# Expert-phase row fetch loop and the output-row gathers: one fetch loop with a substitute for its last trip, and early gathers for two token tiles only

A Trainium2 kernel in raw Bass, reviewed for correctness before it was run.

## The reference

~~~python
import math
import jax, jax.numpy as jnp
from jax import lax
import numpy as np
D_MODEL = 2048
BATCH = 1
SEQ = 128
DEPTH = 1
DEC_BATCH = 1
DEC_SEQ = 256
PAST_LEN = 128
GRID_W = 64
D_MIX = D_MODEL
GLA_WIDTH = D_MIX // 2
GLA_HEADS = 4
GLA_DV = GLA_WIDTH // GLA_HEADS
GLA_DK = GLA_DV // 2
GLA_KDIM = GLA_HEADS * GLA_DK
GLA_RANK = 16
GLA_TAU = 16.0
GLA_CHUNK = 64
HY_WIDTH = D_MIX - GLA_WIDTH
HY_ORDER = 2
HY_SHORT = 3
HY_BANDS = 16
HY_PE_DIM = 1 + 2 * HY_BANDS
HY_FILTER_HIDDEN = 64
HY_TARGET = 1e-2
HY_FAST_PCT = 0.3
HY_SLOW_PCT = 1.5
N_GROUPS = 4
EXP_PER_GROUP = 4
N_EXPERTS = N_GROUPS * EXP_PER_GROUP
TOP_K_IN_GROUP = 2
D_EXPERT = D_MODEL // 4
N_IN_COLS = 2 * GLA_KDIM + 2 * GLA_WIDTH + 2 * GLA_RANK + (HY_ORDER + 1) * HY_WIDTH
EPS = 1e-6
kernel_name = 'hybrid_gla_hyena_hmoe_diffusion_step'
def _rmsnorm(x, g):
    xf = x.astype(jnp.float32)
    y = xf * lax.rsqrt(jnp.mean(xf * xf, axis=-1, keepdims=True) + EPS)
    return (y * g.astype(jnp.float32)).astype(x.dtype)
def _gla_chunked(q, k, v, log_a, s0):
    B, L, H, DK = q.shape
    DV = v.shape[-1]
    C = GLA_CHUNK
    NC = L // C
    q = q.reshape(B, NC, C, H, DK)
    k = k.reshape(B, NC, C, H, DK)
    v = v.reshape(B, NC, C, H, DV)
    b = jnp.cumsum(log_a.reshape(B, NC, C, H, DK), axis=2)
    b_last = b[:, :, -1]
    q_t = q * jnp.exp(b)
    k_t = k * jnp.exp(-b)
    mask = jnp.tril(jnp.ones((C, C), dtype=bool))
    att = jnp.einsum('bnihk,bnjhk->bnhij', q_t, k_t)
    att = jnp.where(mask, att, 0.0)
    o_intra = jnp.einsum('bnhij,bnjhv->bnihv', att, v)
    k_s = k * jnp.exp(b_last[:, :, None] - b)
    upd = jnp.einsum('bnjhk,bnjhv->bnhkv', k_s, v)
    decay = jnp.exp(b_last)
    def step(S, inp):
        d, u = inp
        return d[..., None] * S + u, S
    s_final, s_in = lax.scan(step, s0, (jnp.moveaxis(decay, 1, 0), jnp.moveaxis(upd, 1, 0)))
    s_in = jnp.moveaxis(s_in, 0, 1)
    o_inter = jnp.einsum('bnihk,bnhkv->bnihv', q_t, s_in)
    return (o_intra + o_inter).reshape(B, L, H, DV), s_final
def _short_conv(u, w, b, n_seg):
    B, L, C = u.shape
    seg = L // n_seg
    pad = HY_SHORT // 2
    us = jnp.pad(u.reshape(B, n_seg, seg, C), ((0, 0), (0, 0), (pad, pad), (0, 0)))
    y = sum(us[:, :, j:j + seg] * w[j] for j in range(HY_SHORT)) + b
    return y.reshape(B, L, C)
def _hyena_filters(L, w1, b1, w2, b2, w3, freq):
    f32 = jnp.float32
    t = jnp.arange(L, dtype=f32)
    t01 = t / max(L - 1, 1)
    ang = 2.0 * math.pi * t / L
    bands = jnp.linspace(1e-4, HY_BANDS - 1, HY_BANDS, dtype=f32)
    pe = jnp.concatenate([t01[:, None], jnp.cos(ang[:, None] * bands), -jnp.sin(ang[:, None] * bands)], axis=-1)
    fr = freq.astype(f32)
    hdn = jnp.sin(fr * (pe @ w1.astype(f32) + b1.astype(f32)))
    hdn = jnp.sin(fr * (hdn @ w2.astype(f32) + b2.astype(f32)))
    filt = (hdn @ w3.astype(f32)).reshape(L, 2, HY_ORDER, HY_WIDTH)
    deltas = jnp.abs(jnp.linspace(math.log(HY_TARGET) / HY_SLOW_PCT, math.log(HY_TARGET) / HY_FAST_PCT, HY_WIDTH, dtype=f32))
    filt = filt * jnp.exp(-t01[:, None] * deltas)[:, None, None, :]
    filt = filt / jnp.sum(jnp.abs(filt), axis=(0, 1), keepdims=True)
    full = jnp.concatenate([filt[:, 0], jnp.zeros((1, HY_ORDER, HY_WIDTH), f32), jnp.flip(filt[1:, 1], axis=0)], axis=0)
    return jnp.fft.rfft(full, axis=0)
def _mixer(h, s0_f, s0_b, n_seg, l, p):
    B, L, _ = h.shape
    f32 = jnp.float32
    proj = h @ p['w_in'][l]
    sizes = (GLA_KDIM, GLA_KDIM, GLA_WIDTH, GLA_WIDTH, GLA_RANK, GLA_RANK, (HY_ORDER + 1) * HY_WIDTH)
    q, k, v, g, lr_f, lr_b, u_hy = jnp.split(proj, np.cumsum(sizes)[:-1].tolist(), axis=-1)
    q = q.astype(f32).reshape(B, L, GLA_HEADS, GLA_DK) * (GLA_DK ** -0.5)
    k = k.astype(f32).reshape(B, L, GLA_HEADS, GLA_DK)
    v = v.astype(f32).reshape(B, L, GLA_HEADS, GLA_DV)
    la_f = jax.nn.log_sigmoid((lr_f @ p['w_dec_f'][l] + p['b_dec_f'][l]).astype(f32)).reshape(B, L, GLA_HEADS, GLA_DK) / GLA_TAU
    la_b = jax.nn.log_sigmoid((lr_b @ p['w_dec_b'][l] + p['b_dec_b'][l]).astype(f32)).reshape(B, L, GLA_HEADS, GLA_DK) / GLA_TAU
    o_f, s_f = _gla_chunked(q, k, v, la_f, s0_f.astype(f32))
    o_b, s_b = _gla_chunked(jnp.flip(q, 1), jnp.flip(k, 1), jnp.flip(v, 1), jnp.flip(la_b, 1), s0_b.astype(f32))
    o = _rmsnorm(o_f + jnp.flip(o_b, 1), p['g_gla'][l]).reshape(B, L, GLA_WIDTH)
    y_gla = (o * jax.nn.silu(g.astype(f32))).astype(h.dtype)
    u_hy = _short_conv(u_hy, p['hy_conv_w'][l], p['hy_conv_b'][l], n_seg)
    parts = jnp.split(u_hy.astype(f32), HY_ORDER + 1, axis=-1)
    filt_f = _hyena_filters(L, p['hy_w1'][l], p['hy_b1'][l], p['hy_w2'][l], p['hy_b2'][l], p['hy_w3'][l], p['hy_freq'][l])
    z = parts[0]
    for n in range(HY_ORDER):
        conv = jnp.fft.irfft(jnp.fft.rfft(z, n=2 * L, axis=1) * filt_f[None, :, n], n=2 * L, axis=1)[:, :L]
        z = parts[n + 1] * (conv + p['hy_bias'][l, n].astype(f32) * z)
    y_hy = _rmsnorm(z, p['g_hy'][l]).astype(h.dtype)
    y = jnp.concatenate([y_gla, y_hy], axis=-1) @ p['w_out'][l]
    return y, s_f, s_b
def _moe(h, l, p):
    B, L, D = h.shape
    f32 = jnp.float32
    t = h.reshape(B * L, D)
    lg = (t @ p['w_router_grp'][l] + p['b_router_grp'][l]).astype(f32)
    pg = jax.nn.softmax(lg, axis=-1)
    grp = jnp.argmax(lg, axis=-1)
    p_grp = jnp.take_along_axis(pg, grp[:, None], axis=1)[:, 0]
    le = (t @ p['w_router_exp'][l] + p['b_router_exp'][l]).astype(f32).reshape(-1, N_GROUPS, EXP_PER_GROUP)
    le_sel = jnp.take_along_axis(le, grp[:, None, None], axis=1)[:, 0]
    top_v, top_i = lax.top_k(jax.nn.softmax(le_sel, axis=-1), TOP_K_IN_GROUP)
    top_v = top_v / jnp.sum(top_v, axis=-1, keepdims=True)
    ids = grp[:, None] * EXP_PER_GROUP + top_i
    gates = jnp.sum(jax.nn.one_hot(ids, N_EXPERTS, dtype=f32) * (p_grp[:, None] * top_v)[..., None], axis=1)
    out = jnp.zeros((B * L, D), f32)
    for e in range(N_EXPERTS):
        he = jax.nn.silu(t @ p['w_exp_gate'][l, e]) * (t @ p['w_exp_up'][l, e])
        out = out + gates[:, e:e + 1] * (he @ p['w_exp_down'][l, e]).astype(f32)
    return out.reshape(B, L, D).astype(h.dtype)
def _layer(x, cond, s0_f, s0_b, n_seg, l, p):
    mod = jax.nn.silu(cond) @ p['w_ada'][l] + p['b_ada'][l]
    sh1, sc1, gt1, sh2, sc2, gt2 = jnp.split(mod[:, None, :], 6, axis=-1)
    h = _rmsnorm(x, p['g_pre_mix'][l]) * (1.0 + sc1) + sh1
    y, s_f, s_b = _mixer(h, s0_f, s0_b, n_seg, l, p)
    x = x + gt1 * _rmsnorm(y, p['g_post_mix'][l])
    h = _rmsnorm(x, p['g_pre_ffn'][l]) * (1.0 + sc2) + sh2
    y = _moe(h, l, p)
    x = x + gt2 * _rmsnorm(y, p['g_post_ffn'][l])
    return x, s_f, s_b
def setup_inputs(seed: int = 0) -> dict:
    key = jax.random.key(seed)
    ks = iter(jax.random.split(key, 48))
    def nrm(shape, scale):
        return jax.random.normal(next(ks), shape, jnp.float32) * scale
    def gain(shape):
        return 1.0 + nrm(shape, 0.05)
    D = D_MODEL
    return {
        'x_prompt': nrm((BATCH, SEQ, D), 1.0),
        'x_sample': nrm((DEC_BATCH, DEC_SEQ, D), 1.0),
        'c': nrm((DEC_BATCH, D), 1.0),
        'state_gla_fwd': nrm((DEC_BATCH, DEPTH, GLA_HEADS, GLA_DK, GLA_DV), 1.0),
        'state_gla_bwd': nrm((DEC_BATCH, DEPTH, GLA_HEADS, GLA_DK, GLA_DV), 1.0),
        'c_ctx': nrm((D,), 1.0),
        'w_ada': nrm((DEPTH, D, 6 * D), 0.5 * D ** -0.5),
        'b_ada': nrm((DEPTH, 6 * D), 0.02),
        'g_pre_mix': gain((DEPTH, D)),
        'g_post_mix': gain((DEPTH, D)),
        'g_pre_ffn': gain((DEPTH, D)),
        'g_post_ffn': gain((DEPTH, D)),
        'w_in': nrm((DEPTH, D, N_IN_COLS), D ** -0.5),
        'w_dec_f': nrm((DEPTH, GLA_RANK, GLA_KDIM), GLA_RANK ** -0.5),
        'b_dec_f': nrm((DEPTH, GLA_KDIM), 0.1),
        'w_dec_b': nrm((DEPTH, GLA_RANK, GLA_KDIM), GLA_RANK ** -0.5),
        'b_dec_b': nrm((DEPTH, GLA_KDIM), 0.1),
        'g_gla': gain((DEPTH, GLA_DV)),
        'hy_conv_w': nrm((DEPTH, HY_SHORT, (HY_ORDER + 1) * HY_WIDTH), HY_SHORT ** -0.5),
        'hy_conv_b': nrm((DEPTH, (HY_ORDER + 1) * HY_WIDTH), 0.02),
        'hy_w1': nrm((DEPTH, HY_PE_DIM, HY_FILTER_HIDDEN), HY_PE_DIM ** -0.5),
        'hy_b1': nrm((DEPTH, HY_FILTER_HIDDEN), 0.1),
        'hy_w2': nrm((DEPTH, HY_FILTER_HIDDEN, HY_FILTER_HIDDEN), HY_FILTER_HIDDEN ** -0.5),
        'hy_b2': nrm((DEPTH, HY_FILTER_HIDDEN), 0.1),
        'hy_w3': nrm((DEPTH, HY_FILTER_HIDDEN, 2 * HY_ORDER * HY_WIDTH), HY_FILTER_HIDDEN ** -0.5),
        'hy_freq': gain((DEPTH, HY_FILTER_HIDDEN)),
        'hy_bias': nrm((DEPTH, HY_ORDER, HY_WIDTH), 0.1),
        'g_hy': gain((DEPTH, HY_WIDTH)),
        'w_out': nrm((DEPTH, D_MIX, D), D_MIX ** -0.5),
        'w_router_grp': nrm((DEPTH, D, N_GROUPS), D ** -0.5),
        'b_router_grp': nrm((DEPTH, N_GROUPS), 0.01),
        'w_router_exp': nrm((DEPTH, D, N_EXPERTS), D ** -0.5),
        'b_router_exp': nrm((DEPTH, N_EXPERTS), 0.01),
        'w_exp_gate': nrm((DEPTH, N_EXPERTS, D, D_EXPERT), D ** -0.5),
        'w_exp_up': nrm((DEPTH, N_EXPERTS, D, D_EXPERT), D ** -0.5),
        'w_exp_down': nrm((DEPTH, N_EXPERTS, D_EXPERT, D), D_EXPERT ** -0.5),
    }
def reference(x_prompt, x_sample, c, state_gla_fwd, state_gla_bwd, c_ctx, w_ada, b_ada,
              g_pre_mix, g_post_mix, g_pre_ffn, g_post_ffn, w_in, w_dec_f, b_dec_f, w_dec_b, b_dec_b,
              g_gla, hy_conv_w, hy_conv_b, hy_w1, hy_b1, hy_w2, hy_b2, hy_w3, hy_freq, hy_bias, g_hy,
              w_out, w_router_grp, b_router_grp, w_router_exp, b_router_exp, w_exp_gate, w_exp_up, w_exp_down):
    p = dict(w_ada=w_ada, b_ada=b_ada, g_pre_mix=g_pre_mix, g_post_mix=g_post_mix, g_pre_ffn=g_pre_ffn,
             g_post_ffn=g_post_ffn, w_in=w_in, w_dec_f=w_dec_f, b_dec_f=b_dec_f, w_dec_b=w_dec_b, b_dec_b=b_dec_b,
             g_gla=g_gla, hy_conv_w=hy_conv_w, hy_conv_b=hy_conv_b, hy_w1=hy_w1, hy_b1=hy_b1, hy_w2=hy_w2,
             hy_b2=hy_b2, hy_w3=hy_w3, hy_freq=hy_freq, hy_bias=hy_bias, g_hy=g_hy, w_out=w_out,
             w_router_grp=w_router_grp, b_router_grp=b_router_grp, w_router_exp=w_router_exp,
             b_router_exp=b_router_exp, w_exp_gate=w_exp_gate, w_exp_up=w_exp_up, w_exp_down=w_exp_down)
    rows = x_sample.shape[1] // GRID_W
    zero_state = jnp.zeros((x_prompt.shape[0], GLA_HEADS, GLA_DK, GLA_DV), jnp.float32)
    y_p = x_prompt
    y_s = x_sample
    new_f = []
    new_b = []
    for l in range(DEPTH):
        y_p, s_f, s_b = _layer(y_p, c_ctx[None, :], zero_state, zero_state, 1, l, p)
        new_f.append(s_f.astype(x_prompt.dtype))
        new_b.append(s_b.astype(x_prompt.dtype))
        y_s, _, _ = _layer(y_s, c, state_gla_fwd[:, l], state_gla_bwd[:, l], rows, l, p)
    new_state_gla_fwd = jnp.stack(new_f, axis=1)
    new_state_gla_bwd = jnp.stack(new_b, axis=1)
    return (y_p, y_s, new_state_gla_fwd, new_state_gla_bwd)
_drawn_inputs = setup_inputs
def setup_inputs(seed=0):
    import zlib
    import numpy as np
    out = dict(_drawn_inputs(seed))
    spreads = {}
    factors = {'state_gla_fwd': 8.0, 'g_post_ffn': 4.256}
    for name, (base, spread) in spreads.items():
        noise = np.random.default_rng([zlib.crc32(name.encode()), seed]).standard_normal(out[name].shape)
        drawn = base * np.exp(spread * noise) if base else spread * noise
        out[name] = __import__('jax').numpy.asarray(drawn.astype(out[name].dtype))
    for name, factor in factors.items():
        out[name] = (out[name] * factor).astype(out[name].dtype)
    return out
~~~

## The kernel before

This version passed the check below.

Parts that the change does not touch are left out, as marked.

~~~python
import math
from contextlib import ExitStack
import numpy as np
import concourse.bass as bass
from concourse import mybir
F32 = mybir.dt.float32
I32 = mybir.dt.int32
ALU = mybir.AluOpType
ACT = mybir.ActivationFunctionType
AX = mybir.AxisListType
P = 128
D = 2048
KT = D // P
SEQ, DEC = 128, 256
NT = (SEQ + DEC) // P
TOK = NT * P
COND = [0, 1, 1]
HEADS, DK, DV, CHUNK = 4, 128, 256, 64
NCH = TOK // CHUNK
RANK = 16
TAU = 16.0
HYW = 1024
HALF = HYW // 2
BANDS, HID = 16, 64
PE_DIM = 1 + 2 * BANDS
NG, EPG = 4, 4
NE = NG * EPG
DE = 512
EPS = 1e-6
NCOL = 512
COL_Q, COL_K, COL_V, COL_G = 0, 512, 1024, 2048
COL_LR, COL_HY = 3072, 3104
SLOT = 4096
RING = 3
BLK = 64
MAXB = NE + (2 * TOK - 2) // BLK
Y_ROWS = NE * BLK + 3 * DEC
NO_ROW = 4096
MAGIC = 1.5 * 2.0 ** 23
TWO_PI_HI = 6.28125
TWO_PI_LO = 2 * math.pi - TWO_PI_HI
PI_SAFE = 3.1415925
SEQS = [dict(tiles=[0], re=[0], im=[1]), dict(tiles=[1, 2], re=[2, 3], im=[4, 5])]
NROW = 6
FWD, INV = {}, {}
for _s in SEQS:
    for _t in _s["tiles"]:
        for _r in _s["re"] + _s["im"]:
            FWD[_t, _r] = len(FWD)
for _s in SEQS:
    for _r in _s["re"] + _s["im"]:
        for _t in _s["tiles"]:
            INV[_r, _t] = len(FWD) + len(INV)
def shape_constants():
# ... lines 55 to 67 left out
    base = np.concatenate([ident, tri, sel.reshape(P, 2 * P), total, np.tile(rows, (P, 1)), tokens], 1).astype(np.float32)
# ... lines 69 to 74 left out
    for s in SEQS:
        n = P * len(s["tiles"])
        for a, t in enumerate(s["tiles"]):
            taps = a * P + i
            for part, fn in (("re", np.cos), ("im", np.sin)):
# ... lines 80 to 86 left out
    for s in SEQS:
        n = P * len(s["tiles"])
        for a, t in enumerate(s["tiles"]):
            taps = (a * P + i).astype(np.float64)
            ang = (2 * np.pi * taps / n)[:, None] * bands
# ... lines 92 to 95 left out
N_ROWS = BLK + MAXB + 2 + TOK // BLK + MAXB + 1
class Engine:
    def __init__(self, eng, step_sem):
        self.e, self.step, self.n, self.last = eng, step_sem, {}, None
    def op(self, ins, sem=None):
        sem = self.step if sem is None else sem
        ins.then_inc(sem, 1)
        self.n[sem.name] = self.n.get(sem.name, 0) + 1
        self.last = (sem, self.n[sem.name])
    def sync(self):
        self.e.wait_ge(*self.last)
ARENA = 26112
MIX = 6144
AT_ARENA = RING * SLOT
AT_HT = AT_ARENA + ARENA
AT_MOD = AT_HT + KT * TOK
AT_GAIN = AT_MOD + 6 * NCOL
MEM = AT_GAIN + 4 * NCOL
MOE_SLOTS = [0, SLOT, 2 * SLOT, 20480, 30720, 12288, 16384, 34816, 38912]
LOADS_A_EXPERT = 6
def build(nc, T):
    ctx = ExitStack()
    with ctx:
        def sb(name, shape, dt=F32):
            return ctx.enter_context(nc.sbuf_tensor("s_" + name, shape, dt))
        sems = {}
        def S(name):
            if name not in sems:
                sems[name] = ctx.enter_context(nc.semaphore(name))
            return sems[name]
        mem = sb("mem", [P, MEM])
        ring_mem = mem[:, 0:AT_ARENA]
        arena = mem[:, AT_ARENA:AT_HT]
        hT = mem[:, AT_HT:AT_MOD].rearrange("p (k t) -> p k t", k=KT)
        mod = mem[:, AT_MOD:AT_GAIN].rearrange("p (q n) -> p q n", q=6)
        gain = mem[:, AT_GAIN:MEM].rearrange("p (q n) -> p q n", q=4)
        base = sb("base", [P, 4 * P + 32 + N_ROWS + NT])
        masks = sb("masks", [P, 2, P], I32)
        ones = sb("ones", [P, P])
        reset = sb("reset", [P, TOK])
        attm = sb("attm", [P, 2, 2, P])
        sT = sb("sT", [P, KT, 32])
        modT = sb("modT", [P, 2, 2, KT])
        colA = sb("colA", [P, 50])
        colB = sb("colB", [P, 96])
        hdn = sb("hdn", [HID, TOK])
        stat = sb("stat", [P, 64])
        decs = sb("decs", [P, 2, HEADS, NCH])
        one_col = sb("one_col", [P, 2, 32])
        wpair = sb("wpair", [P, 2, NT])
        tab_i = sb("tab_i", [P, NE], I32)
        idx_i = sb("idx_i", [BLK, MAXB + 1], I32)
        idx_now = sb("idx_now", [BLK, 1], I32)
        early_i = sb("early_i", [P, 2 * NT], I32)
        late_i = sb("late_i", [P, 2 * NT], I32)
        ident, tri = base[:, 0:P], base[:, P:2 * P]
        sel = base[:, 2 * P:4 * P].rearrange("p (c m) -> p c m", c=2)
        total = base[:, 4 * P:4 * P + 32]
        at_row = 4 * P + 32
        pos_row = base[:, at_row:at_row + BLK]
        blk_row = base[:, at_row + BLK:at_row + BLK + MAXB + 2]
        over_row = base[:, at_row + BLK + MAXB + 2:at_row + BLK + MAXB + 2 + TOK // BLK]
        none_row = base[:, at_row + N_ROWS - MAXB - 1:at_row + N_ROWS]
        tok_less = base[:, at_row + N_ROWS:at_row + N_ROWS + NT]
        ps = ctx.enter_context(nc.psum_tensor("ps", [P, 8, NCOL], F32))
        def region(start, *shape, rows=P):
            n = int(np.prod(shape))
            assert start + n <= ARENA, (start, n)
            v = arena[0:rows, start:start + n]
            if len(shape) == 1:
                return v
            names = "abcde"[:len(shape)]
            sizes = dict(zip(names, shape))
            return v.rearrange(f"p ({' '.join(names)}) -> p {' '.join(names)}", **sizes)
        x_sb = region(2 * MIX, NT, D)
        y_sb = region(3 * MIX, NT, D)
        h_tm = region(0, NT, D)
        w1s = region(24576, HID, rows=PE_DIM)
        w2s = region(24640, HID, rows=HID)
        pe_sb = region(24704, TOK, rows=PE_DIM)
        ftmp = region(25088, 2, TOK, rows=HID)
        rowsA = region(25856, P, rows=50)
        rowsB = region(25984, P, rows=96)
        wlr = region(21504, KT, 2 * RANK)
        wdec = region(22016, 2, NCOL)
        lrT = region(23040, TOK)
        fcol = region(23424, 4, rows=HID)
        qf = region(0, HEADS, TOK)
        kf = region(1536, HEADS, TOK)
        Tb = [region(3072 + 1536 * d, HEADS, TOK) for d in range(2)]
        Pb = [region(MIX + 3072 * d, HEADS, TOK) for d in range(2)]
        Bb = [region(MIX + 1536 + 3072 * d, HEADS, TOK) for d in range(2)]
        ksT = [region(2 * MIX + 1536 * d, NT, HEADS * DK) for d in range(2)]
        vtm = region(2 * MIX + 3072, NT, HEADS * DV)
# ... lines 190 to 221 left out
        r_nb, r_end, r_first, r_cmp = small(NE), small(NE), small(NE), small(NE, TOK // BLK)
        r_sl, r_n, r_pos = small(2 * NT), small(2 * NT), small(2 * NT)
        r_step, r_blk, r_tok = small(2 * NT, MAXB + 2), small(2 * NT, MAXB + 1), small(2 * NT, BLK)
        r_sel = at(rt_at[0], NT, EPG * NG)
# ... lines 226 to 238 left out
        h_dram = nc.dram_tensor("h_rows", [TOK, D], F32).ap()
        y_dram = nc.dram_tensor("y_slots", [Y_ROWS, D], F32).ap()
        gate_dram = nc.dram_tensor("gate_rows", [2, D], F32).ap()
# ... lines 242 to 285 left out
        SCAN = [[(0, None, 0), (1, 0, 1), (2, 2, 3), (3, 3, 4), (4, 4, 5)],
                [(1, None, 0), (0, 0, 1), (5, 2, 3), (4, 3, 4), (3, 4, 5)]]
        STATE_IN = [{1: 0, 2: 2, 3: 3, 4: 4, 5: 5}, {0: 0, 5: 2, 4: 3, 3: 4, 2: 5}]
        ADA_BANK = 6
        ADA_KEYS = ["ada0", "ada1", "ada2", "ada3", "ada4", "ada5"]
        CHUNKS, PIECES = 16, 4
        ADA_SUMS = {("q", 1): 0, ("k", 1): 1, ("v1", 0): 2, ("v1", 1): 3, ("g0", 0): 4, ("g0", 1): 5, ("g1", 0): 6,
                    ("g1", 1): 7, ("hy00", 0): 8, ("hy00", 1): 9, ("hy01", 1): 10, ("wo0", 1): 11, ("wo1", 0): 12,
                    ("wo1", 1): 13, ("wo2", 1): 14, ("wo3", 0): 15}
        PIECES_AFTER = {1: 4, 2: 2, 4: 4, 5: 1, 6: 4, 7: 3, 8: 4, 9: 4, 10: 3, 11: 4, 12: 3, 13: 4, 14: 2, 15: 4,
# ... lines 296 to 308 left out
        SUMS_AT = [AT_MOD if m % 2 == 0 or m in (1, 13) else AT_ARENA + (0 if m < 11 else MIX) for m in range(CHUNKS)]
# ... lines 310 to 318 left out
        HYENA_BLOCKS = [(0, 0, None), (0, 1, None), (0, 2, 0), (1, 1, 1), (1, 0, 2), (1, 2, 3)]
        TURNED = {c: f"zx{hb}{part}{NT - 1}" for hb, part, c in HYENA_BLOCKS if c is not None}
        block = ctx.enter_context(nc.Block())
        @block.tensor
        def _(pe):
# ... lines 324 to 479 left out
            def hy_turn(hb, part):
                wait_read(pe, "dve", f"hy{hb}{part}_3")
                for t in range(NT):
# ... lines 483 to 486 left out
                    m.then_inc(filled(key), 1)
            def transform(src, rows, tiles, key, bank, readers):
                take(pe, bank, key, readers)
                for t in tiles:
                    m = mm(ps[:, bank, :], dft[:, FWD[t, rows], :], src(t), start=(t == tiles[0]),
                           stop=(t == tiles[-1]))
                m.then_inc(filled(key), 1)
            def filter_taps(ho):
# ... lines 495 to 502 left out
            def filter_norms(ho):
                pe.wait_ge(S("absf_ready"), NT * (ho + 1))
                for s, q in enumerate(SEQS):
                    take(pe, 4 + s, f"norm{ho}{s}")
                    for t in q["tiles"]:
                        m = mm(ps[:, 4 + s, :], ones[:, :], fs[:, t, :], start=(t == q["tiles"][0]),
                               stop=(t == q["tiles"][-1]))
                    m.then_inc(filled(f"norm{ho}{s}"), 1)
            def filter_spectrum(ho):
# ... lines 512 to 515 left out
                for q in SEQS:
                    for r in q["re"]:
                        transform(lambda t: fs[:, t, :], r, q["tiles"], f"G{ho}{r}", 4 + nth % 2, ("act",))
                        nth += 1
                    for r in q["im"]:
                        transform(lambda t: ff[:, t, 0, :], r, q["tiles"], f"G{ho}{r}", 4 + nth % 2, ("act",))
                        nth += 1
            def long_conv(ho):
# ... lines 524 to 527 left out
                for q in SEQS:
                    for re, im in zip(q["re"], q["im"]):
                        for r in (re, im):
                            transform(lambda t: zx[:, 0, t, :], r, q["tiles"], f"Z{ho}{r}", (4, 5, 0, 1, 2, 3)[nth],
                                      ("dve",))
                            nth += 1
                for s, q in enumerate(SEQS):
                    rows = q["re"] + q["im"]
                    pe.wait_ge(S("Y_ready"), 6 * ho + (2, 6)[s])
                    for t in q["tiles"]:
                        take(pe, t, f"c{ho}{t}")
                        for r in rows:
# ... lines 540 to 623 left out
            pe.wait_ge(S("slots_ready"), 1)
            take(pe, 7, "index")
            mm(ps[0:BLK, 7, 0:MAXB + 1], ones[:, 0:BLK], none_row, start=True, stop=False)
            for i in range(2 * NT):
                m = mm(ps[0:BLK, 7, 0:MAXB + 1], r_tok[:, i, :], r_blk[:, i, :], start=False, stop=(i == 2 * NT - 1))
            m.then_inc(filled("index"), 1)
            wait_read(pe, "act", "h223")
            pe.wait_ge(S("tables_ready"), 1)
            nblk = pe.value_load(tab_i[0:1, NE - 1:NE], min_val=NE, max_val=MAXB)
            for j in range(LOADS_A_EXPERT):
                pe.sem_inc(S(f"used{j}"), 1)
            pe.sem_inc(S("x_turns"), 1)
            pe.wait_ge(S("x_gathered"), 16)
            turn_rows()
            def weights_in(e, j):
                i = LOADS_A_EXPERT * e + j
                pe.wait_ge(S(f"w{i % len(MOE_SLOTS)}"), 16 * (i // len(MOE_SLOTS) + 1))
            def expert_block(e, b):
                pe.wait_ge(S("he_ready"), b + 1)
                pe.wait_ge(S("x_turned"), b * 2 + 2)
                for kh in range(2):
                    for which in range(2):
                        weights_in(e, 2 * kh + which)
                    for k in range(8):
                        for which in range(2):
# ... lines 649 to 651 left out
                            if k == 7:
                                m.then_inc(S(f"used{2 * kh + which}"), 1)
                pe.wait_ge(S("x_gathered"), b * 16 + 32)
                pe.nop(nofuse=True)
                turn_rows()
# ... lines 657 to 674 left out
            for e in range(NE):
                end = pe.value_load(tab_i[0:1, e:e + 1], min_val=1, max_val=MAXB)
                with pe.Fori(first, end) as b:
                    expert_block(e, b)
                first = end
            pe.wait_ge(S("y_read_act"), nblk + 1)
            pe.wait_ge(S("y_read_dve"), nblk + 1)
            pe.nop(nofuse=True)
            for c in range(2):
# ... lines 684 to 689 left out
        def _(sp):
# ... lines 691 to 742 left out
            sp.wait_ge(S("h_stored"), 16 * NT)
            sp.wait_ge(S("x_gathered"), 16)
            load_weights(0, 5)
            load_weights(1, 0)
# ... lines 747 to 760 left out
        def _(pool):
# ... lines 762 to 808 left out
            for hb in range(2):
                for o in range(2):
                    ho = 2 * hb + o
                    cols = slice(hb * HALF, (hb + 1) * HALF)
                    if ho > 0:
                        pool.wait_ge(S("fsd_ready"), NT * ho)
                    if o == 0:
                        pool.dma_start(decay, T["k_decay"][:, :, cols]).then_inc(S("in_decay"), 16)
                    pool.dma_start(w3, w3v[:, :, o, cols]).then_inc(S("in_w3"), 16)
                    pool.dma_start(biasr[0:1, :], T["hy_bias"][0, o:o + 1, cols]).then_inc(S("in_bias"), 16)
            pool.wait_ge(S("mod_ready"), 2)
            for c in range(2):
                pool.dma_start(gate_dram[c].rearrange("(j n) -> j n", j=4), mod[c:P:32, 2, :]
                               ).then_inc(S("gate_rows"), 16)
            wait_read(pool, "dve", "c32")
            for t in range(NT):
                pool.dma_start(x_sb[:, t, :], x_rows[t]).then_inc(S("in_x_again"), 16)
            pool.wait_ge(S("gate_rows"), 32)
            wait_read(pool, "act", "yT17")
            for t in range(NT):
                pool.dma_start(y_sb[:, t, :], gate_dram[COND[t]:COND[t] + 1, :].broadcast_to([P, D])
                               ).then_inc(S("in_gate"), 16)
            pool.wait_ge(S("mod_ready"), 4)
            g.op(nc.gpsimd.memset(wr, 0.0))
            g.sync()
            wrg, wre = T["w_router_grp"][0], T["w_router_exp"][0]
            pool.dma_start(wr[:, :, 0:NG], wrg.rearrange("(k p) n -> p k n", p=P)).then_inc(S("in_router"), 16)
            pool.dma_start(wr[:, :, NG:NG + NE], wre.rearrange("(k p) n -> p k n", p=P)).then_inc(S("in_router"), 16)
            pool.dma_start(br[:, 0:NG], T["b_router_grp"].broadcast_to([P, NG])).then_inc(S("in_router"), 16)
            pool.dma_start(br[:, NG:NG + NE], T["b_router_exp"].broadcast_to([P, NE])).then_inc(S("in_router"), 16)
            pool.wait_ge(S("h_stored"), 16 * NT)
            pool.wait_ge(S("tables_ready"), 1)
            wait_read(pool, "dve", "index")
            nblk = pool.value_load(tab_i[0:1, NE - 1:NE], min_val=NE, max_val=MAXB)
            last = pool.value_load(tab_i[0:1, NE - 2:NE - 1], min_val=1, max_val=MAXB - 1)
            def fetch(b):
                pool.wait_ge(S("x_turns"), b * 2 + 1)
                pool.nop(nofuse=True)
                nc.gpsimd.tensor_copy(idx_now[:, :], idx_i[:, bass.ds(b, 1)]).then_inc(S("idx_in"), 1)
                pool.wait_ge(S("idx_in"), b + 1)
                pool.nop(nofuse=True)
                pool.indirect_dma_start(out=hg, out_offset=None, in_=h_dram,
                                        in_offset=bass.IndirectOffsetOnAxis(ap=idx_now[:, :], axis=0),
                                        bounds_check=TOK - 1, oob_is_err=False).then_inc(S("x_gathered"), 16)
            def gather_y(index):
                for t in range(NT):
                    for r in range(2):
                        i = r * NT + t
                        pool.indirect_dma_start(out=yga[t][r], out_offset=None, in_=y_dram,
                                                in_offset=bass.IndirectOffsetOnAxis(ap=index[:, i:i + 1], axis=0),
                                                bounds_check=Y_ROWS - 1, oob_is_err=False
                                                ).then_inc(S(f"y_gathered{t}{r}"), 16)
            with pool.Fori(0, last + 2) as b:
                fetch(b)
            pool.wait_ge(S("y_stored"), last * 32 + 1)
            pool.nop(nofuse=True)
            pool.wait_ge(S("slots_split"), 1)
            i = LOADS_A_EXPERT * NE - 1
            pool.wait_ge(S(f"w{i % len(MOE_SLOTS)}"), 16 * (i // len(MOE_SLOTS) + 1))
            gather_y(early_i)
            with pool.Fori(last + 2, nblk + 1) as b:
                fetch(b)
            for t in range(NT):
                for r in range(2):
                    pool.wait_ge(S(f"y_gathered{t}{r}"), 16)
            pool.wait_ge(S("y_stored"), nblk * 32 + 1)
            pool.nop(nofuse=True)
            gather_y(late_i)
        @block.scalar
        def _(act):
            a = Engine(act, S("act_step"))
            A = nc.scalar.activation
            def load(dst, src, sem):
                act.dma_start(dst, src).then_inc(S(sem), 16)
            load(rowsB[0:72, :], T["hy_conv_w"][0].rearrange("j (m p) -> (j m) p", p=P), "in_rowsB")
            load(rowsB[72:96, :], T["hy_conv_b"][0].rearrange("(m p) -> m p", p=P), "in_rowsB")
            for dst, src in ((w1s, T["hy_w1"][0]), (w2s, T["hy_w2"][0]), (pe_sb, T["k_pe"]),
                             (fcol[:, 0:1], T["hy_b1"].rearrange("a h -> h a")),
                             (fcol[:, 1:2], T["hy_b2"].rearrange("a h -> h a")),
                             (fcol[:, 2:3], T["hy_freq"].rearrange("a h -> h a"))):
                load(dst, src, "in_mlp")
            for t in range(NT):
                load(x_sb[:, t, :], x_rows[t], "in_x")
            wait_read(act, "dve", "colA")
            act.wait_ge(S("sT_zero"), 1)
            for c in range(2):
                a.op(A(sT[:, :, c], colA[:, 16 * c:16 * c + 16], ACT.Silu), S("sT_ready"))
            act.wait_ge(S("sin_arg"), 1)
            a.op(A(ftmp[:, 1, :], ftmp[:, 0, :], ACT.Sin), S("hid_ready"))
            def squares(src, junk, col):
                a.sync()
                a.op(A(junk, src, ACT.Square, accum_out=stat[:, col:col + 1]))
            def roots(col, n, width):
                a.sync()
                s = stat[:, col:col + n]
                a.op(A(s, s, ACT.Sqrt, bias=stat[:, 62:63], scale=1.0 / width), S("rms"))
            act.wait_ge(S("in_x"), 16 * NT)
            for t in range(NT):
                squares(x_sb[:, t, :], h_tm[:, t, :], t)
            act.wait_ge(S("eps_ready"), 1)
            roots(0, NT, D)
            act.wait_ge(S("sin_arg"), 2)
            a.op(A(hdn[:, :], ftmp[:, 0, :], ACT.Sin), S("hdn_ready"))
            def h_columns(name):
                for kt in range(KT):
                    b = read(act, f"{name}{kt}")
                    a.op(A(hT[:, kt, :], ps[:, b, 0:TOK], ACT.Copy), freed("act", f"{name}{kt}"))
            h_columns("xT")
            def copy_out(key, dst, func=ACT.Copy):
                b = read(act, key)
                n = dst.shape[-1]
                a.op(A(dst, ps[:, b, 0:n], func), freed("act", key))
# ... lines 921 to 1013 left out
                        a.sync()
                    c = 36 + 4 * t + nb
                    a.op(A(h_tm[:, t, nb * NCOL:(nb + 1) * NCOL], ps[:, b, :], ACT.Square,
                           accum_out=stat[:, c:c + 1]), freed("act", key))
                    if nb == 3:
                        norm_tile(t)
            h_columns2(1)
            h_columns2(2)
            b = read(act, "routerT")
            a.op(A(rT, ps[:, b, 0:TOK], ACT.Copy), freed("act", "routerT"))
            def h_rows(t):
                for g in range(4):
                    b = read(act, f"h2{t}{g}")
                    a.op(A(h_tm[:, t, g * NCOL:(g + 1) * NCOL], ps[:, b, :], ACT.Copy), freed("act", f"h2{t}{g}"))
            h_rows(0)
            act.wait_ge(S("exp_arg"), 1)
            a.op(A(r_ex.rearrange("p a t e -> p (a t e)"), r_ex.rearrange("p a t e -> p (a t e)"), ACT.Exp), S("exp_done"))
            h_rows(1)
            h_rows(2)
            def turned(value):
                for i in range(2):
                    act.wait_ge(S("x_turns"), value + i)
                    A(hgT[:, 8 * i:8 * i + 8, :].rearrange("p k s -> p (k s)"), ps[:, 2 + i, :],
                      ACT.Copy).then_inc(S("x_turned"), 1)
            act.wait_ge(S("tables_ready"), 1)
            nblk = act.value_load(tab_i[0:1, NE - 1:NE], min_val=NE, max_val=MAXB)
            act.wait_ge(S("y_filled"), 16 * 3)
            act.sem_inc(S("y_read_act"), 1)
            act.sem_inc(S("y_stored"), 1)
            turned(2)
            with act.Fori(0, nblk) as b:
                act.wait_ge(S("used3"), b + 2)
                act.wait_ge(S("he_ready"), b + 1)
                A(sg, ps[BLK:2 * BLK, 0, :], ACT.Silu).then_inc(S("sg_ready"), 1)
                turned(b * 2 + 4)
                act.wait_ge(S("used5"), b + 2)
                act.wait_ge(S("y_stored"), b * 32 + 1)
                A(ysl[:, 0, :], ps[:, 4, :], ACT.Copy).then_inc(S("y_read_act"), 1)
                act.wait_ge(S("y_read_act"), b + 2)
                act.wait_ge(S("y_read_dve"), b + 2)
                rows = y_dram[bass.ds(b * BLK, BLK), :].rearrange("r (a c n) -> r a c n", a=2, c=2)
                for c in range(2):
                    act.dma_start(rows[:, :, c, :], ysl[c * BLK:(c + 1) * BLK, :, :]).then_inc(S("y_stored"), 16)
            def weigh(t):
                act.wait_ge(S(f"y_gathered{t}0"), 32)
                a.op(A(yga[t][0], yga[t][0], ACT.Copy, scale=wpair[:, 0, t:t + 1]), S("y_weighed"))
            weigh(0)
            for t in range(NT):
                if t + 1 < NT:
                    weigh(t + 1)
                act.wait_ge(S("y_added"), t + 1)
                squares(yga[t][0], y_sb[:, 0, :], 32 + t)
                roots(32 + t, 1, D)
            act.wait_ge(S("state_out"), 16 * 2 * HEADS)
        @block.vector
        def _(dve):
            v = Engine(dve, S("dve_step"))
            ve = nc.vector
            rms_n = [0]
            def inverse_roots(col, n):
                rms_n[0] += 1
                dve.wait_ge(S("rms"), rms_n[0])
                v.op(ve.reciprocal(stat[:, col:col + n], stat[:, col:col + n]))
                v.sync()
            v.op(ve.memset(stat[:, 62:63], EPS), S("eps_ready"))
            b = read(dve, "colA")
            v.op(ve.tensor_copy(colA[:, :], ps[:, b, 0:50]), freed("dve", "colA"))
            b = read(dve, "colB")
            v.op(ve.tensor_copy(colB[:, :], ps[:, b, 0:96]), freed("dve", "colB"))
            def sine_argument(key, bcol):
                b = read(dve, key)
                u, n = ftmp[:, 0, :], ftmp[:, 1, :]
                v.op(ve.tensor_scalar(u, ps[0:HID, b, 0:TOK], fcol[:, bcol:bcol + 1], fcol[:, 2:3], ALU.add, ALU.mult),
                     freed("dve", key))
                v.sync()
                v.op(ve.tensor_scalar(n, u, 1 / (2 * math.pi), MAGIC, ALU.mult, ALU.add))
                v.sync()
                v.op(ve.tensor_scalar(n, n, MAGIC, None, ALU.subtract))
                v.sync()
                v.op(ve.scalar_tensor_tensor(out=u, in0=n, scalar=-TWO_PI_HI, in1=u, op0=ALU.mult, op1=ALU.add))
                v.sync()
                v.op(ve.scalar_tensor_tensor(out=u, in0=n, scalar=-TWO_PI_LO, in1=u, op0=ALU.mult, op1=ALU.add))
                v.sync()
                v.op(ve.tensor_scalar(u, u, PI_SAFE, -PI_SAFE, ALU.min, ALU.max), S("sin_arg"))
            dve.wait_ge(S("in_mlp"), 16 * 6)
            sine_argument("hid1", 0)
            def mod_row(q):
                b = read(dve, ADA_KEYS[q])
                dve.wait_ge(S("in_rows"), 16 * 10)
# ... lines 1103 to 1112 left out
            def ada_chunk(m):
# ... lines 1114 to 1116 left out
                for i in range(PIECES):
                    n = PIECES * m + i
                    dve.wait_ge(S(f"piece{n % 2}"), 32 * (n // 2 + 1))
                    for k in range(4):
                        for c in range(2):
# ... lines 1122 to 1124 left out
                            else:
                                if c == 0:
                                    v.sync()
                                last = (k == 3 and c == 1)
                                v.op(ve.scalar_tensor_tensor(out=o, in0=w, scalar=scale, in1=o, op0=ALU.mult, op1=ALU.add),
                                     S("piece_used") if last else None)
                v.sync()
                dve.sem_inc(S("chunk_ready"), 1)
# ... lines 1133 to 1160 left out
            LAST = (CHUNK - 1, 0)
            chunks = lambda x: x.rearrange("p h (c s) -> p (h c) s", s=CHUNK)
            for d in range(2):
# ... lines 1164 to 1169 left out
                v.sync()
                last = chunks(Bb[d])[:, :, LAST[d]:LAST[d] + 1].to_broadcast([P, HEADS * NCH, CHUNK])
                v.op(ve.tensor_tensor(chunks(Tb[d]), last, chunks(Bb[d]), ALU.subtract), S("decay_sums"))
            ada_chunk(1)
            wait_read(dve, "act", "q_3")
# ... lines 1175 to 1241 left out
            def filters(ho):
# ... lines 1243 to 1254 left out
                for q in SEQS:
                    v.op(ve.memset(ff[0:1, q["tiles"][0], 1, :], 0.0))
                dve.wait_ge(S("in_bias"), 16 * (ho + 1))
                v.sync()
                for s, q in enumerate(SEQS):
                    for t in q["tiles"]:
                        for d in range(2):
                            v.op(ve.tensor_tensor(ff[:, t, d, :], ff[:, t, d, :], Gs[:, 3 + s, :], ALU.mult))
                v.sync()
                for q in SEQS:
                    f0 = ff[0:1, q["tiles"][0], 0, :]
                    v.op(ve.tensor_tensor(f0, f0, biasr[0:1, :], ALU.add))
                v.sync()
# ... lines 1268 to 1335 left out
            ada_chunk(12)
            dve.wait_ge(S("in_gate"), 16 * NT)
            for nb in range(4):
                if nb == 1:
# ... lines 1340 to 1383 left out
            step(ve.tensor_reduce(r_top, r_ex[:, 1], AX.X, ALU.max))
            step(ve.tensor_tensor(r_ex[:, 1], r_ex[:, 1], over(r_top, 4), ALU.subtract), S("exp_arg"))
            dve.wait_ge(S("exp_done"), 1)
            step(ve.tensor_reduce(r_pg, r_ex[:, 0], AX.X, ALU.add))
            step(ve.reciprocal(r_pg, r_pg))
            first_largest(r_ex[:, 1], r_oh[:, 0], r_top)
            step(ve.scalar_tensor_tensor(out=r_ex[:, 0], in0=r_oh[:, 0], scalar=-2.0, in1=r_ex[:, 1], op0=ALU.mult,
                                         op1=ALU.add))
            first_largest(r_ex[:, 0], r_oh[:, 1], r_m2)
            step(ve.tensor_tensor(r_t1, r_m2, r_top, ALU.add))
            step(ve.reciprocal(r_t1, r_t1))
            step(ve.tensor_tensor(r_pg, r_pg, r_t1, ALU.mult))
            step(ve.tensor_tensor(wpair[:, 0, :], r_pg, r_top, ALU.mult))
            step(ve.tensor_tensor(wpair[:, 1, :], r_pg, r_m2, ALU.mult))
            for r in range(2):
                for g in range(NG):
                    gg = r_grp[:, :, g:g + 1].to_broadcast([P, NT, EPG])
                    v.op(ve.tensor_tensor(r_one[:, r, :, g * EPG:(g + 1) * EPG], r_oh[:, r], gg, ALU.mult))
            v.sync()
            step(ve.tensor_tensor(r_pair, r_one[:, 0], r_one[:, 1], ALU.add), S("pairs_ready"))
            b = read(dve, "rank")
            count = ps[:, b, NT * NE:(NT + 1) * NE]
            step(ve.tensor_tensor(r_cmp, count.unsqueeze(2).to_broadcast([P, NE, TOK // BLK]),
                                  over_row.unsqueeze(1).to_broadcast([P, NE, TOK // BLK]), ALU.is_gt))
            step(ve.tensor_reduce(r_nb, r_cmp, AX.X, ALU.add))
            step(ve.tensor_tensor_scan(r_end, ones[:, 0:NE], r_nb, 0.0, ALU.mult, ALU.add))
            step(ve.tensor_tensor(r_first, r_end, r_nb, ALU.subtract))
            rank = ps[:, b, 0:NT * NE].rearrange("p (t e) -> p t e", e=NE)
            step(ve.scalar_tensor_tensor(out=r_slot, in0=r_first.unsqueeze(1).to_broadcast([P, NT, NE]), scalar=float(BLK),
                                         in1=rank, op0=ALU.mult, op1=ALU.add), freed("dve", "rank"))
            for r in range(2):
                v.op(ve.tensor_tensor(r_one[:, r], r_one[:, r], r_slot, ALU.mult))
            v.sync()
            step(ve.tensor_reduce(r_sl, r_one.rearrange("p r t e -> p (r t) e"), AX.X, ALU.add))
            for i in range(2 * NT):
                v.op(ve.tensor_scalar(r_step[:, i, :], blk_row, r_sl[:, i:i + 1], None, ALU.is_le, ALU.add,
                                      accum_out=r_n[:, i:i + 1]))
            v.sync()
            v.op(ve.tensor_tensor(r_blk, r_step[:, :, 0:MAXB + 1], r_step[:, :, 1:MAXB + 2], ALU.subtract))
            step(ve.scalar_tensor_tensor(out=r_pos, in0=r_n, scalar=-float(BLK), in1=r_sl, op0=ALU.mult, op1=ALU.add))
            for i in range(2 * NT):
                v.op(ve.tensor_scalar(r_tok[:, i, :], pos_row, r_pos[:, i:i + 1], tok_less[:, i % NT:i % NT + 1],
                                      ALU.is_equal, ALU.mult), S("slots_ready") if i == 2 * NT - 1 else None)
            v.op(ve.tensor_copy(tab_i[:, :], r_end), S("tables_ready"))
            b = read(dve, "index")
            v.op(ve.tensor_copy(idx_i[:, :], ps[0:BLK, b, 0:MAXB + 1]), freed("dve", "index"))
            v.op(ve.tensor_scalar(r_first[:, 0:1], r_end[:, NE - 2:NE - 1], float(BLK), None, ALU.mult))
            v.sync()
            step(ve.tensor_scalar(r_n, r_sl, r_first[:, 0:1], float(NO_ROW), ALU.is_ge, ALU.mult))
            step(ve.tensor_tensor(r_pos, r_sl, r_n, ALU.add))
            v.op(ve.tensor_copy(early_i[:, :], r_pos))
            step(ve.tensor_tensor(r_n, r_sl, r_n, ALU.subtract))
            step(ve.tensor_scalar(r_n, r_n, float(NO_ROW), None, ALU.add))
            step(ve.tensor_copy(late_i[:, :], r_n), S("slots_split"))
            dve.wait_ge(S("tables_ready"), 1)
            nblk = dve.value_load(tab_i[0:1, NE - 1:NE], min_val=NE, max_val=MAXB)
            for name in ("he_ready", "he_turned", "y_read_dve"):
                dve.sem_inc(S(name), 1)
            with dve.Fori(0, nblk) as b:
                dve.wait_ge(S("used3"), b + 2)
                dve.wait_ge(S("sg_ready"), b + 1)
                ve.tensor_tensor(he, sg, ps[0:BLK, 0, :], ALU.mult).then_inc(S("he_ready"), 1)
                dve.wait_ge(S("he_turns"), b + 1)
                ve.tensor_copy(heT.rearrange("p k s -> p (k s)"), ps[:, 1, 0:4 * BLK]).then_inc(S("he_turned"), 1)
                dve.wait_ge(S("used5"), b + 2)
                dve.wait_ge(S("y_stored"), b * 32 + 1)
                ve.tensor_copy(ysl[:, 1, :], ps[:, 5, :]).then_inc(S("y_read_dve"), 1)
            dve.wait_ge(S("y_stored"), nblk * 32 + 1)
            dve.nop(nofuse=True)
            def combine(t):
                dve.wait_ge(S("y_weighed"), t + 1)
                y0, y1 = yga[t]
                dve.wait_ge(S(f"y_gathered{t}1"), 32)
                v.op(ve.scalar_tensor_tensor(out=y0, in0=y1, scalar=wpair[:, 1, t:t + 1], in1=y0, op0=ALU.mult,
                                             op1=ALU.add), S("y_added"))
                v.sync()
                if t < 2:
                    for j in range(4):
                        read(dve, f"gate1{j}{t}")
                v.op(ve.tensor_tensor(y1.rearrange("p (j n) -> p j n", j=4), y0.rearrange("p (j n) -> p j n", j=4),
                                      ps[:, 4 * COND[t]:4 * COND[t] + 4, :], ALU.mult))
            def add_residual(t):
                inverse_roots(32 + t, 1)
                v.op(ve.scalar_tensor_tensor(out=yga[t][0], in0=yga[t][1], scalar=stat[:, 32 + t:33 + t],
                                             in1=x_sb[:, t, :], op0=ALU.mult, op1=ALU.add), S("out_ready"))
            combine(0)
            for t in range(1, NT):
                combine(t)
                add_residual(t - 1)
            add_residual(NT - 1)
_INS = ["x_prompt", "x_sample", "c", "state_gla_fwd", "state_gla_bwd", "c_ctx", "w_ada", "b_ada", "g_pre_mix",
        "g_post_mix", "g_pre_ffn", "g_post_ffn", "w_in", "w_dec_f", "b_dec_f", "w_dec_b", "b_dec_b", "g_gla",
        "hy_conv_w", "hy_conv_b", "hy_w1", "hy_b1", "hy_w2", "hy_b2", "hy_w3", "hy_freq", "hy_bias", "g_hy", "w_out",
        "w_router_grp", "b_router_grp", "w_router_exp", "b_router_exp", "w_exp_gate", "w_exp_up", "w_exp_down"]
_OUTS = [("y_prompt", (1, SEQ, D)), ("y_sample", (1, DEC, D)), ("new_fwd", (1, 1, HEADS, DK, DV)),
         ("new_bwd", (1, 1, HEADS, DK, DV))]
def kernel(**inputs):
    import concourse.bacc as bacc
    from concourse.bass_utils import run_bass_kernel_spmd
    nc = bacc.Bacc("TRN2", target_bir_lowering=False, num_devices=1)
    arrays = {name: np.ascontiguousarray(inputs[name]) for name in _INS}
    arrays.update(shape_constants())
    T = {name: nc.dram_tensor("in_" + name, a.shape, mybir.dt.from_np(a.dtype), kind="ExternalInput").ap()
         for name, a in arrays.items()}
    for name, shape in _OUTS:
        T[name] = nc.dram_tensor("out_" + name, shape, F32, kind="ExternalOutput").ap()
    build(nc, T)
    r = run_bass_kernel_spmd(nc, [{"in_" + name: a for name, a in arrays.items()}], core_ids=[0])
    return tuple(r.results[0]["out_" + name] for name, _ in _OUTS)
~~~

## The change

The Pool queue fetches exactly `nblk` blocks of token rows in one loop, instead of splitting the loop around the early gather and making a final fetch that brings no rows. A one-element DRAM copy supplies the last increment of `x_gathered`, so the PE's fixed wait pattern still holds. Tiles 0 and 1 keep the early/late split of the output gather. Tile 2 is gathered once at the end from the full slot table `slot_i`, which saves two indirect DMAs and a pass over the out-of-range indices.

~~~diff
--- before.py
+++ after.py
@@ -141,8 +141,9 @@
         hdn = sb("hdn", [HID, TOK])
         stat = sb("stat", [P, 64])
         decs = sb("decs", [P, 2, HEADS, NCH])
         one_col = sb("one_col", [P, 2, 32])
+        slot_i = sb("slot_i", [P, 2, NT], I32)
         wpair = sb("wpair", [P, 2, NT])
         tab_i = sb("tab_i", [P, NE], I32)
         idx_i = sb("idx_i", [BLK, MAXB + 1], I32)
         idx_now = sb("idx_now", [BLK, 1], I32)
@@ -849,32 +850,33 @@
                 pool.nop(nofuse=True)
                 pool.indirect_dma_start(out=hg, out_offset=None, in_=h_dram,
                                         in_offset=bass.IndirectOffsetOnAxis(ap=idx_now[:, :], axis=0),
                                         bounds_check=TOK - 1, oob_is_err=False).then_inc(S("x_gathered"), 16)
-            def gather_y(index):
-                for t in range(NT):
+            def gather_y(index, tiles):
+                for t in tiles:
                     for r in range(2):
                         i = r * NT + t
                         pool.indirect_dma_start(out=yga[t][r], out_offset=None, in_=y_dram,
                                                 in_offset=bass.IndirectOffsetOnAxis(ap=index[:, i:i + 1], axis=0),
                                                 bounds_check=Y_ROWS - 1, oob_is_err=False
                                                 ).then_inc(S(f"y_gathered{t}{r}"), 16)
-            with pool.Fori(0, last + 2) as b:
+            with pool.Fori(0, nblk) as b:
                 fetch(b)
+            pool.wait_ge(S("in_gate"), 16 * NT)
+            pool.dma_start(gate_dram[1:2, 0:1], gate_dram[0:1, 0:1]).then_inc(S("x_gathered"), 16)
             pool.wait_ge(S("y_stored"), last * 32 + 1)
             pool.nop(nofuse=True)
             pool.wait_ge(S("slots_split"), 1)
             i = LOADS_A_EXPERT * NE - 1
             pool.wait_ge(S(f"w{i % len(MOE_SLOTS)}"), 16 * (i // len(MOE_SLOTS) + 1))
-            gather_y(early_i)
-            with pool.Fori(last + 2, nblk + 1) as b:
-                fetch(b)
-            for t in range(NT):
+            gather_y(early_i, range(2))
+            for t in range(2):
                 for r in range(2):
                     pool.wait_ge(S(f"y_gathered{t}{r}"), 16)
             pool.wait_ge(S("y_stored"), nblk * 32 + 1)
             pool.nop(nofuse=True)
-            gather_y(late_i)
+            gather_y(late_i, range(2))
+            gather_y(slot_i.rearrange("p r t -> p (r t)"), range(2, NT))
         @block.scalar
         def _(act):
             a = Engine(act, S("act_step"))
             A = nc.scalar.activation
@@ -1054,9 +1056,9 @@
                 rows = y_dram[bass.ds(b * BLK, BLK), :].rearrange("r (a c n) -> r a c n", a=2, c=2)
                 for c in range(2):
                     act.dma_start(rows[:, :, c, :], ysl[c * BLK:(c + 1) * BLK, :, :]).then_inc(S("y_stored"), 16)
             def weigh(t):
-                act.wait_ge(S(f"y_gathered{t}0"), 32)
+                act.wait_ge(S(f"y_gathered{t}0"), 32 if t < 2 else 16)
                 a.op(A(yga[t][0], yga[t][0], ACT.Copy, scale=wpair[:, 0, t:t + 1]), S("y_weighed"))
             weigh(0)
             for t in range(NT):
                 if t + 1 < NT:
@@ -1424,8 +1426,9 @@
             for i in range(2 * NT):
                 v.op(ve.tensor_scalar(r_tok[:, i, :], pos_row, r_pos[:, i:i + 1], tok_less[:, i % NT:i % NT + 1],
                                       ALU.is_equal, ALU.mult), S("slots_ready") if i == 2 * NT - 1 else None)
             v.op(ve.tensor_copy(tab_i[:, :], r_end), S("tables_ready"))
+            v.op(ve.tensor_copy(slot_i.rearrange("p r t -> p (r t)"), r_sl))
             b = read(dve, "index")
             v.op(ve.tensor_copy(idx_i[:, :], ps[0:BLK, b, 0:MAXB + 1]), freed("dve", "index"))
             v.op(ve.tensor_scalar(r_first[:, 0:1], r_end[:, NE - 2:NE - 1], float(BLK), None, ALU.mult))
             v.sync()
@@ -1452,9 +1455,9 @@
             dve.nop(nofuse=True)
             def combine(t):
                 dve.wait_ge(S("y_weighed"), t + 1)
                 y0, y1 = yga[t]
-                dve.wait_ge(S(f"y_gathered{t}1"), 32)
+                dve.wait_ge(S(f"y_gathered{t}1"), 32 if t < 2 else 16)
                 v.op(ve.scalar_tensor_tensor(out=y0, in0=y1, scalar=wpair[:, 1, t:t + 1], in1=y0, op0=ALU.mult,
                                              op1=ALU.add), S("y_added"))
                 v.sync()
                 if t < 2:
~~~

## The check

The check is the build for the chip, then a run in the instruction-level simulator with its race detector on. The run must end, and the outputs must be finite and agree with the reference within bounds. The ways it can end:

A. it passes
B. a data race: two accesses to the same memory (SBUF, PSUM or DRAM) that nothing orders, a PSUM bank conflict among them
C. a semaphore race: a wait that different increments can meet, or an increment or clear that is not ordered with a wait and can change what the wait sees
D. deadlock or hang: instructions wait on each other for ever, whether the build finds the cycle, the simulator stops, or the run times out
E. NaN or inf turns up in an output or on the way
F. wrong values: finite, but they differ from the reference by more than the check allows
G. a read of memory that was never written or still holds another tile's data, or an access out of bounds
H. the build refuses the kernel: no space, an operand or instruction that the hardware rules do not allow, or a check of the builder such as low-precision accumulation
I. the chip stops the program with an error

## The review, before the run

**`x_gathered`, totals.** Before, `fetch(b)` ran for b = 0..nblk, giving 16·(nblk+1). Now nblk fetches give 16·nblk, and the copy `gate_dram[1:2, 0:1] <- gate_dram[0:1, 0:1]` adds 16. The PE's largest wait is `b * 16 + 32` at b = nblk−1, which is 16·(nblk+1). The totals match, so nothing starves.

**`x_gathered`, order.** This place deserves the least trust. Every `fetch(b)` opens with `pool.wait_ge(S("x_turns"), b * 2 + 1)`. The PE raises `x_turns` past that only after its wait on the previous fetch, so two fetches never shared the semaphore in flight.

The new copy has no such wait. Ahead of it stands only `pool.wait_ge(S("in_gate"), 16 * NT)`, met long before by the gate loads. Pool therefore issues fetch nblk−1 and the copy back to back.

Take nblk = 20. Fetches 0..18 leave 304. Fetch 19 (up to 64 rows of 8 KiB) and the 4-byte copy are then both outstanding, each worth 16. In block 18 the PE waits for 18·16+32 = 320, meant to mean that fetch 19 has landed. The copy's 16, or any mix of 16 out of the 32, also reaches 320.

The Trainium skill's DMA page says that DMA engines finish independently, that a shared queue does not order completions, and that two DMAs in flight on one semaphore can satisfy a wait early. `turn_rows()` could then read `hg` while fetch 19 is writing it. So the wait can be met by different increments, with a data race on `hg` behind it. The overlap exists for every nblk, at least 16 here.

By contrast `y_stored` is sound. Pool waits for `last * 32 + 1` while later stores go on, but ACT starts block `last`'s stores only after its own wait at the same value. Block `last`'s increments are ordered after those that Pool's wait counts; the two on `x_gathered` are not ordered.

**`gate_dram`.** Pool waits `gate_rows` at 32 and then `in_gate` at 48, so the earlier writes and broadcast reads visible here are done before the copy. Safe.

**Extra PE turn.** The last `turn_rows()` transposes the old `hg` again. No expert block follows to use the result, and the `x_turns` and `x_turned` counts are unchanged. Safe.

**`slot_i`.** DVE writes it from `r_sl`, already synchronised. The later `v.sync()` on `dve_step` covers the copy before `slots_split` rises, and Pool waits on `slots_split`. The order (r t) matches `i = r * NT + t`. The F32 to I32 copy has the same form as `early_i`. It costs 24 bytes a partition; the listed tensors come to about 211,850 of roughly 212,992 bytes, so it fits. `rearrange` is called on the tensor handle rather than on a slice, a small build doubt.

**`y_gathered`.** Tiles 0 and 1 receive 16+16 and are waited for at 32. Tile 2 receives 16 and both consumers wait for 16. Pool waits for 16 on tiles 0 and 1 before the late gathers overwrite them. Safe.

**`yga` and `y_dram`.** The early gather keeps its three guards: `y_stored`, `slots_split` and the last weight load. It writes a subset of what it wrote before. Tile 2 is gathered after `nblk * 32 + 1`, when all blocks are stored, with indices below MAXB·64 = 1728, under `Y_ROWS` = 1792. Every row is in range, so the single gather fills the tile.

**Deadlock.** Fetch nblk−1 needs only turn nblk−2. The early gather needs stores from earlier blocks, and PE no longer depends on Pool after the copy. No cycle.

**Numerics.** The arithmetic is unchanged. Values go wrong only if the early wake-up on `hg` occurs.

The main uncertainty is whether the detector treats same-queue DMA completions as ordered. If it does, the version passes. If it checks only memory, the same flaw appears as a race on `hg`.

Chances: A 19%, B 11%, C 62%, D 2%, E 1%, F 1%, G 1%, H 2%, I 1%.

Forecast: C

## The result

The version failed with a semaphore race.

~~~text
SemaphoreRace: PE (I-3980) waits for semaphore $161 x_gathered >= 288, which can be met by Pool (I-5062) (incremented it to 288) and also by Pool (I-5066) (incremented it to 304): on hardware the wait may pass after either.
~~~

## The repair

A later version passed the same check. Against the failing version:

~~~diff
--- before.py
+++ after.py
@@ -856,18 +856,20 @@
                     for r in range(2):
                         i = r * NT + t
                         pool.indirect_dma_start(out=yga[t][r], out_offset=None, in_=y_dram,
                                                 in_offset=bass.IndirectOffsetOnAxis(ap=index[:, i:i + 1], axis=0),
                                                 bounds_check=Y_ROWS - 1, oob_is_err=False
                                                 ).then_inc(S(f"y_gathered{t}{r}"), 16)
             with pool.Fori(0, nblk) as b:
                 fetch(b)
             pool.wait_ge(S("in_gate"), 16 * NT)
+            pool.wait_ge(S("x_gathered"), nblk * 16)
+            pool.nop(nofuse=True)
             pool.dma_start(gate_dram[1:2, 0:1], gate_dram[0:1, 0:1]).then_inc(S("x_gathered"), 16)
             pool.wait_ge(S("y_stored"), last * 32 + 1)
             pool.nop(nofuse=True)
             pool.wait_ge(S("slots_split"), 1)
             i = LOADS_A_EXPERT * NE - 1
             pool.wait_ge(S(f"w{i % len(MOE_SLOTS)}"), 16 * (i // len(MOE_SLOTS) + 1))
             gather_y(early_i, range(2))
             for t in range(2):
                 for r in range(2):
~~~

## Why

The fault is that the copy added after the fetch loop increments `x_gathered` without waiting for the last fetch. The lines are `with pool.Fori(0, nblk) as b:` with `fetch(b)`, followed by `pool.wait_ge(S("in_gate"), 16 * NT)` and `pool.dma_start(gate_dram[1:2, 0:1], gate_dram[0:1, 0:1]).then_inc(S("x_gathered"), 16)`.

In the earlier version every increment of `x_gathered` on Pool came from `fetch(b)`, which opens with `pool.wait_ge(S("x_turns"), b * 2 + 1)`. The PE gets `x_turns` that far only after its own wait on the previous fetch. No two gathers were therefore outstanding on the semaphore together, and that held for the old extra trip b = `nblk` as well. The substitute copy kept the increment and dropped this gate. Its only wait is on `in_gate`, which says nothing about fetches.

The message fits this arithmetic. Two different Pool instructions are named, and the printed Pool code has two that increment `x_gathered`: the indirect DMA in the loop and the copy. The copy is the later one, so it is the increment to 304. The total is 16·(nblk+1) = 304, so nblk is 18 in this run.

The last fetch, b = 17, brings the count to 288. The PE's wait `pe.wait_ge(S("x_gathered"), b * 16 + 32)` asks for 288 at b = 16, where it stands for "fetch 17 has landed". Once fetch 17 is issued, nothing makes Pool wait for it before the copy, so both DMAs can be outstanding. Increments of either can then carry the count to 288, which is what the tool objects to.

Past that wait come `pe.nop(nofuse=True)` and `turn_rows()`, which turns the rows the fetch puts in `hg`.

The repair puts `pool.wait_ge(S("x_gathered"), nblk * 16)` before the copy. With nblk = 18 this is a wait for 288, and until the copy is issued only fetches can supply that. The copy's 16 can then only move the count from 288 to 304, so the PE's wait for 288 implies that fetch 17 is complete. Its next wait, 304 at b = 17, can be met only by the copy. This is a cure, since it restores the lost order. The PE may still see 304 when it looks for 288, and that is harmless.

The added `pool.nop(nofuse=True)` follows the form used after several other waits whose value is computed at run time. No run shows whether the repair needs it. The `slot_i` table, the two-tile early gather and the changed `y_gathered` thresholds are the same in the failing and the repaired version, so they do not fail the check by themselves.

The evidence does not settle whether the detector would also have reported a data race on `hg`, because the one message shown is about the semaphore.

## On a chip

It could do harm on a chip: the Trainium skill's page "DMA: Bandwidth & Descriptors" reports stale reads on trn2 when two DMAs in flight share one semaphore, because early engine completions of the second fill the count of the first. Here engines that have finished both DMAs could make up for engines still writing fetch 17, and the PE would turn stale rows of `hg`. No chip run of this kernel is shown.

## The review in hindsight

The review named both the cause and the letter. The deciding step was to ask what kept two fetches apart on `x_gathered`, to find it in `pool.wait_ge(S("x_turns"), b * 2 + 1)`, and to see that the copy "has no such wait". Matching totals alone ("The totals match, so nothing starves") would have passed this version. Its worked case with nblk = 20 has the same shape as the real one, where nblk is 18 and the PE's block is 16.

One detail is right as a count but too broad for hardware: "The copy's 16, or any mix of 16 out of the 32, also reaches 320." The DMA page says a semaphore increment lands only after every earlier write from the same SDMA engine. On one engine the copy's increment should therefore follow the data of a fetch queued there before it. The early pass on hardware would come from a mix across engines, some counted twice and some not yet at all. The conclusion does not change.

## What to carry to other kernels

When a stand-in replaces the last trip of a loop to keep a semaphore total right, carry over the order that the trip's waits gave as well as its increment. For each wait on a DMA semaphore, list every DMA that can be outstanding on it at that moment: if there are two, a count below the full total of both does not say which one landed. Where a wait must mean that the first has landed, wait for the first DMA's full count before issuing the second, as the repair does, or give each DMA in flight its own semaphore.
